# A change to a kernel

A Trainium2 kernel in raw Bass. Each change is traced through the code before it is run; then its result is given, and at the end why.

## The inputs

From the reference program:

~~~python
D_MODEL = 1024
BATCH = 1
SEQ = 256
DEPTH = 2
DEC_BATCH = 8
DEC_SEQ = 4
PAST_LEN = 2048
PAGE_SIZE = 128
N_MIXERS = 2
N_A_LAYERS = (DEPTH + 1) // 2
N_B_LAYERS = DEPTH // 2
S5_GROUP = 16
S5_GROUPS = D_MODEL // S5_GROUP
S5_STATE = 64
S5_DT_MIN = 1e-3
S5_DT_MAX = 1e-1
HG_EXPAND = 128
HG_HEADS = D_MODEL // HG_EXPAND
HG_DK = HG_EXPAND
HG_FDIM = HG_HEADS * HG_DK
HG_DV = D_MODEL // HG_HEADS
HG_CHUNK = 64
PEER_HEADS = 8
PEER_NKEYS = 128
PEER_EXPERTS = PEER_NKEYS * PEER_NKEYS
PEER_TOPK = 16
PEER_DKEY = 256
PEER_HALF = PEER_DKEY // 2
PEER_BLOCK = 256
RMS_EPS = 1e-6
kernel_name = "hybrid_s5_hgrn2_peer_step"
F32 = jnp.float32
~~~

The reference program's inputs, by name, type and shape:

~~~text
x_prompt: float32 [1, 256, 1024]
x_sample: float32 [8, 4, 1024]
state_s5_re: float32 [1, 8, 64, 64]
state_s5_im: float32 [1, 8, 64, 64]
state_hgrn: float32 [1, 8, 8, 128, 128]
norm_mix: float32 [2, 1024]
norm_ffn: float32 [2, 1024]
norm_final: float32 [1024]
s5_lambda_re: float32 [1, 64, 64]
s5_lambda_im: float32 [1, 64, 64]
s5_log_dt: float32 [1, 64]
s5_b_re: float32 [1, 64, 64, 16]
s5_b_im: float32 [1, 64, 64, 16]
s5_c_re: float32 [1, 64, 16, 64]
s5_c_im: float32 [1, 64, 16, 64]
s5_d: float32 [1, 1024]
s5_w_glu: float32 [1, 1024, 2048]
hg_w_in: float32 [1, 1024, 4096]
hg_lower_bounds: float32 [2, 1024]
hg_norm_w: float32 [1, 128]
hg_w_out: float32 [1, 1024, 1024]
peer_w_q: float32 [2, 1024, 2048]
peer_keys1: float32 [2, 128, 128]
peer_keys2: float32 [2, 128, 128]
peer_u: float32 [2, 16384, 1024]
peer_v: float32 [2, 16384, 1024]
~~~

## The kernel

This version passes the check below. Parts that the changes do not touch are left out, as marked.

~~~python
from contextlib import ExitStack
import numpy as np
import concourse.bass as bass
from concourse import mybir
F32 = mybir.dt.float32
F16 = mybir.dt.float16
I32 = mybir.dt.int32
U32 = mybir.dt.uint32
ACT = mybir.ActivationFunctionType
ALU = mybir.AluOpType
AX = mybir.AxisListType
ds = bass.ds
P = 128
D = 1024
KC = D // P
TP, NB, LS = 256, 8, 4
TS = NB * LS
T = TP + TS
TILES = [(0, P), (P, P), (2 * P, TS)]
PAIRS = 32
GH = 16
QC = 4
HH = 8
CH = 64
NCH = TP // CH
PH, NK, TK = 8, 128, 16
RECTS = [(0, 1, 16), (1, 1, 8), (2, 2, 5), (4, 4, 3), (8, 8, 1)]
NC_ = sum(r * c for _, r, c in RECTS)
GT = 8
RING = 4
# ... lines 31 to 34 left out
SC = 16.0
UNSC = 1.0 / (SC * SC)
UA, UB = 72, 96
SEGMENTS = [("glu", 16), ("wq0", 16), ("ua0", UA), ("ub0", NK - UA), ("v0", NK), ("win", 32), ("wout", 8),
            ("wq1", 16), ("ua1", UA), ("ub1", NK - UA), ("v1", NK)]
FIRST, _n = {}, 0
for _name, _c in SEGMENTS:
    FIRST[_name] = _n
# ... lines 43 to 48 left out
N_BLOCKS = dict(SEGMENTS)
ACC = [[(c, 0, 0, T)] for c in range(6)] + \
      [[(0, T, 0, 512 - T), (1, T, 512 - T, 2 * T - 512)], [(2, T, 0, 512 - T), (3, T, 512 - T, 2 * T - 512)]]
class Count:
    def __init__(self, eng, sem):
        self.eng, self.sem, self.n, self.loop = eng, sem, 0, None
    def add(self, ins):
        ins.then_inc(self.sem, 1)
        self.n += 1
        return self.n
    def wait(self, n=None):
        v = self.n if n is None else n
        self.eng.wait_ge(self.sem, v if self.loop is None else v + self.loop)
    def link(self, ins):
        self.add(ins)
        self.wait()
    def enter(self, i, first, per):
        self.start, self.per, self.loop = self.n, per, (i - first) * per
    def leave(self, trips):
        assert self.n - self.start == self.per, (self.n - self.start, self.per)
        self.n, self.loop = self.start + trips * self.per, None
def build(nc, t_in, t_out):
    with ExitStack() as ctx:
        def sb(name, shape, dt=F32):
            return ctx.enter_context(nc.sbuf_tensor(name, shape, dt))
        def sem(name):
            return ctx.enter_context(nc.semaphore(name))
        big = sb("big", [P, NK * T])
        xT = sb("xT", [P, KC, T])
        hT = sb("hT", [P, KC, T])
        hs = sb("hs", [P, 2, KC, T], F16)
# ... lines 80 to 110 stand in the diff
            return big[:, off:off + n]
        loaded = [sem(f"loaded{k}") for k in range(RING)]
        scaled = sem("scaled")
# ... lines 114 to 116 left out
        used = sem("used")
        hs_hi = sem("hs_hi")
        hs_lo = sem("hs_lo")
        s_const = sem("s_const")
# ... lines 121 to 133 left out
        block = ctx.enter_context(nc.Block())
        def zbank(k):
            return ps[:, 4 + k, 0:T]
        def lo_done(eng, name, i, k):
            lo_half_done(eng, name, i, k, 1)
        def lo_half_done(eng, name, i, k, h):
            eng.wait_ge(lo_pool if name in BY_POOL else lo_dve, i * 2 * RING + (2 * (LO_FIRST[name] + k) + h + 1))
        def block_used(eng, name, i, k):
            eng.wait_ge(used, i * 2 * RING + 2 * (FIRST[name] + k + 1))
        def stream_segment(sp, name, before):
            src, trips = t_in[name], N_BLOCKS[name] // RING
            def load(i, k):
                sp.dma_start(ring[:, k, :], src[i * RING + k]).then_inc(loaded[k], 16)
# ... lines 147 to 155 left out
        def split_hi(act, name, i, k):
            i, k = (i, k) if k < RING else (i + 1, k - RING)
            n0 = FIRST[name]
            act.wait_ge(loaded[k], i * 16 + 16 * (n0 // RING + 1))
            scale = SC
            if name in BY_POOL:
                nc.scalar.activation(ring[:, k, :], ring[:, k, :], ACT.Copy, scale=SC).then_inc(scaled, 1)
                act.wait_ge(scaled, i * RING + (LO_FIRST[name] + k + 1))
                scale = 1.0
            for h in range(2):
                if not (n0 == 0 and isinstance(i, int) and i == 0 and k < 2):
                    act.wait_ge(used, i * 2 * RING + (2 * (n0 + k) - 3 + h))
                cols = slice(h * HALF, (h + 1) * HALF)
                nc.scalar.activation(wsp[:, k % 2, 0, cols], ring[:, k, cols], ACT.Copy,
                                     scale=scale).then_inc(hi_ready, 1)
        def split_lo(eng, name, i, k):
            i, k = (i, k) if k < RING else (i + 1, k - RING)
            for h in range(2):
                eng.wait_ge(hi_ready, i * 2 * RING + (2 * (FIRST[name] + k) + h + 1))
                cols = slice(h * HALF, (h + 1) * HALF)
                hi, lo, w = wsp[:, k % 2, 0, cols], wsp[:, k % 2, 1, cols], ring[:, k, cols]
                if name in BY_POOL:
                    nc.gpsimd.tensor_tensor(lo, w, hi, ALU.subtract).then_inc(lo_pool, 1)
                else:
                    nc.vector.scalar_tensor_tensor(out=lo, in0=w, scalar=SC, in1=hi, op0=ALU.mult,
                                                   op1=ALU.subtract).then_inc(lo_dve, 1)
# ... lines 182 to 185 left out
        def per_block(eng, name, split, post, a=0, b=None, ahead=0, following=()):
            trips = N_BLOCKS[name] // RING
            b = trips if b is None else b
            def body(i, first, last):
                for k in range(RING):
                    if split and not (last and k >= 2):
                        split(eng, name, i, k + 2)
                    elif split and k - 2 < len(following):
                        split(eng, following[k - 2], 0, k - 2)
                    post(i, k, first)
# ... lines 196 to 209 left out
        def three_passes(out, slot, c, hi, lo, start, stop, **kw):
            w_hi, w_lo = (wsp[:, slot, f, c * P:(c + 1) * P] for f in range(2))
            nc.tensor.matmul(out, w_hi, hi, start=start, stop=False, **kw)
            nc.tensor.matmul(out, w_hi, lo, start=False, stop=False, **kw)
            return nc.tensor.matmul(out, w_lo, hi, start=False, stop=stop, **kw)
        def project(pe, name, wait_bank, after=None, a=0, b=None, inputs=None):
            def post(i, k, first):
                wait_bank(i, k, first)
                for c in range(KC):
# ... lines 219 to 222 left out
                    mm = three_passes(zbank(k), k % 2, c, hs[:, 0, c, :], hs[:, 1, c, :], c == 0, c == KC - 1)
                    if c % 4 == 3:
                        mm.then_inc(used, 1)
# ... lines 226 to 233 left out
        def x_chunk(eng, k, c):
            if k == 0:
                eng.wait_ge(s_x, 16)
            elif k == 1:
                eng.wait_ge(glu_x, c + 1)
            elif k == 3:
                eng.wait_ge(hg_x, c + 1)
            else:
                eng.wait_ge(pacc[k // 2 - 1], sum(len(ACC[m]) for m in range(c + 1)))
# ... lines 243 to 246 left out
        def norm_act(act, k, following=None):
# ... lines 248 to 252 left out
            nc.scalar.activation(std[:, :], norm_bank(k), ACT.Sqrt, bias=epsc[:, 0:1],
                                 scale=1.0 / D).then_inc(norm_std, 1)
# ... lines 255 to 260 left out
        def norm_pe(pe, k):
            for c in range(KC):
                pe.wait_ge(norm_sq, KC * k + c + 1)
                mm = nc.tensor.matmul(norm_bank(k), ones[:, :], square(c), start=(c == 0), stop=(c == KC - 1))
            mm.then_inc(norm_ss, 1)
# ... lines 266 to 297 left out
        btr = [a.rearrange("p (r m) -> p r m", r=2) for a in (hs_half.bitcast(F32)[:, 0:1024], s5_take(1024))]
# ... lines 299 to 303 left out
        s0 = s5_take(2 * PAIRS * NB).rearrange("p (r q b) -> p r q b", r=2, q=PAIRS)
        sa = [s5_take(2 * PAIRS * NB).rearrange("p (r q b) -> p r q b", r=2, q=PAIRS) for _ in range(2)]
        fin5 = s5_take(2 * PAIRS * 9).rearrange("p (r q b) -> p r q b", r=2, q=PAIRS)
# ... lines 307 to 313 stand in the diff
        s5_in = sem("s5_in")
        s5_s0 = sem("s5_s0")
        s5_exp = sem("s5_exp")
# ... lines 317 to 349 left out
        def s5_params_dve(v, cnt):
# ... lines 351 to 399 left out
            sh = [P, PAIRS, GH]
# ... lines 401 to 422 left out
        def s5_table_dve(v, cnt):
# ... lines 424 to 428 left out
            def products(q, w):
                for k in range(2):
                    sh = [P, 2, q.stop - q.start, w]
# ... lines 432 to 494 left out
        def fill_diag(dst, src, c, done, scale=1.0):
# ... lines 496 to 523 left out
            def body(i, first, last):
                for k in range(8):
                    add_in(i, k, first)
                    if k:
                        mul_out(i, k - 1, first)
                    elif not first:
                        mul_out(i - 1, 7, False)
# ... lines 531 to 558 left out
            def body(i, first, last):
                for k in range(8):
                    x = k // QC
                    if k % QC == 0:
                        pe.wait_ge(s5_trc, i * 4 + 2 * x + 2)
                    if not (first and k < 2):
                        pe.wait_ge(s5_min, i * 16 + 2 * (k - 2) + 2)
                        pe.wait_ge(s5_smp, i * 8 + k - 1)
                    for r in range(2):
                        mm = nc.tensor.matmul(ps[:, 2 + 2 * (k % 2) + r, 0:T], btr[x][:, r, (k % QC) * P:(k % QC + 1) * P],
                                              hT[:, ds(i * 2 + x, 1), :].rearrange("p o t -> p (o t)"),
                                              start=True, stop=True)
                    mm.then_inc(s5_bu, 1)
                    if k >= 3:
                        c_products(i, k - 3, first)
                    elif not first:
                        c_products(i - 1, 5 + k, False)
                    if k in (1, 2):
                        transposes(i, 1, first, k - 1)
                    elif k in (5, 6) and not last:
                        transposes(i + 1, 0, False, k - 5)
# ... lines 580 to 603 left out
            def body(i, first, last):
                for k in range(8):
                    x, q = k // QC, k % QC
                    act.wait_ge(s5_bu, i * 8 + k + 1)
                    nc.scalar.activation(
                        ST[:, :, ds(i * 8 + k, 1), TP:T].rearrange("p r o t -> p r (o t)"),
                        ps[:, 2 + 2 * (k % 2):4 + 2 * (k % 2), TP:T], ACT.Copy).then_inc(s5_smp, 1)
                    if k >= 2:
                        end_of(i, k - 2)
                    elif not first:
                        end_of(i - 1, 6 + k)
                    nxt = (i, 1, first) if x == 0 else (i + 1, 0, False)
                    if q == 0 and not (x and last):
                        fill_b(*nxt)
                    elif q == 1:
                        if not first:
                            act.wait_ge(s5_cs, i * 8 + 4 * x - 4)
                        elif x == 0:
                            act.wait_ge(s5_zc, 2)
                        fill_diag(cdiag[x][:, 0:2, :], craw, i * 2 + x, s5_dc)
                        fill_diag(cdiag[x][:, 2:3, :], craw[:, 0:1, :], i * 2 + x, s5_dc, scale=-1.0)
                    elif q == 3 and not (x and last):
                        copy_b(*nxt)
# ... lines 627 to 629 left out
        def s5_pairs_dve(v, cnt):
# ... lines 631 to 639 left out
            def scan_out(i, k, first):
# ... lines 641 to 652 left out
                nc.vector.tensor_tensor(pout[k % 4][0], zsc[k % 2][:, 0:1, :].to_broadcast(sh),
                                        e_of(pair), ALU.mult).then_inc(s5_mout, 1)
# ... lines 655 to 659 left out
            def body(i, first, last):
                for k in range(8):
                    mul_in(i, k, first)
                    if k:
                        scan_out(i, k - 1, first)
                    elif not first:
                        scan_out(i - 1, 7, False)
                    if k % QC == 0 and not first:
                        y_prompt(i - 1, k // QC)
                    if last and k % 2:
                        s5_sample_step(v, cnt, 0, k // 2)
# ... lines 671 to 692 left out
        def s5_samples_dve(v, cnt):
# ... lines 694 to 699 left out
            v.wait_ge(s5_cs, PAIRS)
# ... lines 701 to 704 left out
            v.wait_ge(s5_end, PAIRS)
# ... lines 706 to 713 left out
        def s5_out_pe(pe):
            pe.wait_ge(s5_min, 2 * PAIRS)
            pe.wait_ge(s5_smp, PAIRS)
            for c in range(KC):
# ... lines 718 to 722 left out
                for q in range(QC):
                    for r in range(2):
                        mm = nc.tensor.matmul(ps[:, 2 + c % 4, 0:TS], cdiag[c % 2][:, r, q * P:(q + 1) * P],
                                              ST[:, r, c * QC + q, TP:T],
                                              start=(q == 0 and r == 0), stop=(q == QC - 1 and r == 1))
                mm.then_inc(s5_y, 1)
# ... lines 729 to 734 left out
        def s5_out_act(act):
            for k in range(2):
                split_hi(act, "glu", 0, k)
            for c in range(KC + 4):
# ... lines 739 to 744 left out
                if c >= 4:
                    act.wait_ge(s5_yp, c - 3)
                    act.wait_ge(s5_yd, c - 3)
                    nc.scalar.activation(hT[:, c - 4, :], hT[:, c - 4, :], ACT.Gelu).then_inc(s5_g, 1)
# ... lines 749 to 756 left out
        def glu_pe(pe):
            pe.wait_ge(s5_min, 2 * PAIRS)
# ... lines 759 to 762 left out
        def glu_act(act):
            act.wait_ge(s5_y, KC)
            def post(i, k, first):
                if k % 2:
# ... lines 767 to 770 left out
                    nc.scalar.activation(sig[m], zbank(k), ACT.Sigmoid, scale=UNSC).then_inc(glu_sig, 1)
            per_block(act, "glu", split_hi, post, ahead=2, following=["wq0"])
        def glu_dve(v):
# ... lines 774 to 776 left out
            def post(i, k, first):
                if k % 2:
# ... lines 779 to 782 left out
                    nc.vector.scalar_tensor_tensor(out=gated[m], in0=zbank(k - 1), scalar=UNSC, in1=sig[m],
                                                   op0=ALU.mult, op1=ALU.mult).then_inc(glu_mul, 1)
                    v.wait_ge(glu_mul, i * 2 + m + 1)
                    x = xT[:, ds(i * 2 + m, 1), :].rearrange("p o t -> p (o t)")
                    nc.vector.tensor_tensor(x, x, gated[m], ALU.add).then_inc(glu_x, 1)
            per_block(v, "glu", split_lo, post, ahead=2)
# ... lines 789 to 795 stand in the diff
            a = bg(o, n)
            o += n
            return a.bitcast(dt) if dt else a
        NS = 3 * NK
        score = bg(UA * T, 2 * PH * NS).rearrange("p (b n) -> p b n", b=2 * PH)
        assert UA * T + 2 * PH * NS <= UB * T
        ksp = take(2 * NK).bitcast(F16).rearrange("p (f n k) -> p f n k", f=2, n=2)
# ... lines 803 to 805 left out
        rest = [take(NK) for _ in range(3)]
# ... lines 807 to 810 left out
        gate = take(3 * P).rearrange("p (j h k) -> p j h k", j=3, h=PH)
# ... lines 812 to 820 left out
        assert o <= NK * T
# ... lines 822 to 827 left out
        pge = [sem(f"peer_gelu{L}") for L in range(2)]
        psh = [sem(f"peer_shift{L}") for L in range(2)]
        pex = [sem(f"peer_exp{L}") for L in range(2)]
        pgt = [sem(f"peer_gate{L}") for L in range(2)]
# ... lines 832 to 841 stand in the diff
        pah = [sem(f"peer_act_hi{L}") for L in range(2)]
        pal = [sem(f"peer_act_lo{L}") for L in range(2)]
        def peer_query_pe(pe, L):
            def scores(i, k, first):
# ... lines 846 to 851 left out
                for j, (t0, w) in enumerate(TILES):
                    for n, (f, m) in enumerate(((0, 0), (1, 0), (0, 1))):
                        mm = nc.tensor.matmul(ps[0:w, k % 2, j * NK:(j + 1) * NK], qsp[k % 2][:, f, t0:t0 + w],
                                              ksp[:, m, k % 2, :], start=(n == 0), stop=(n == 2))
                mm.then_inc(psc[L], 1)
# ... lines 857 to 864 left out
        def peer_query_act(act, L):
# ... lines 866 to 869 left out
            nc.scalar.activation(ksp[:, 0], keysT[:, L], ACT.Copy, scale=SC).then_inc(pkh[L], 1)
            def scores_out(i, k):
                act.wait_ge(psc[L], i * 4 + k + 1)
                nc.scalar.activation(score[:, ds(i * 4 + k, 1), :].rearrange("p o n -> p (o n)"),
                                     ps[:, k % 2, 0:NS], ACT.Copy, scale=UNSC).then_inc(pss[L], 1)
            def post(i, k, first):
# ... lines 876 to 881 left out
                for dst in (q16[k % 2], qsp[k % 2][:, 0, :]):
                    nc.scalar.activation(dst, zbank(k), ACT.Copy, scale=UNSC * SC).then_inc(pq[L], 1)
# ... lines 884 to 897 left out
        def states_out(eng, L):
            for o_ in ((out_s5,), (out_hgp, out_hgs))[L]:
                eng.wait_ge(o_, 16)
# ... lines 901 to 926 left out
        def peer_pairs_dve(v, cnt, L):
            vv = nc.vector
            L_ = cnt.link
            for j, (_, w) in enumerate(TILES):
# ... lines 931 to 933 left out
                for src, dst in ((val, cand), (idf, cidx)):
                    at = 0
                    for a0, na, nb in RECTS:
                        sh = [w, PH, na, nb]
# ... lines 938 to 952 left out
                sh = [w, TK, NC_]
                for h in range(PH):
# ... lines 955 to 957 left out
                    L_(vv.tensor_tensor(e, e, cidx[0:w, h, None, :].to_broadcast(sh), ALU.mult))
                    L_(vv.tensor_reduce(eid[0:w, j, h * TK:(h + 1) * TK], e, AX.X, ALU.add))
                vv.tensor_tensor(gate[0:w, j], sc[0:w, j], sc[0:w, j, :, 0:1].to_broadcast([w, PH, TK]),
                                 ALU.subtract).then_inc(psh[L], 1)
                L_(vv.tensor_copy(eii[0:w, j], eid[0:w, j]))
                cnt.add(vv.tensor_scalar(e12i[0:w, j, 0], eii[0:w, j], 7, None, ALU.arith_shift_right))
                L_(vv.tensor_scalar(e12i[0:w, j, 1], eii[0:w, j], NK - 1, None, ALU.bitwise_and))
                L_(vv.tensor_copy(e12[0:w, j], e12i[0:w, j]))
        def peer_softmax_dve(v, cnt, L):
            vv = nc.vector
            L_ = cnt.link
            for j, (_, w) in enumerate(TILES):
                v.wait_ge(pex[L], j + 1)
                L_(vv.tensor_reduce(sm[0:w, j], gate[0:w, j], AX.X, ALU.add))
                L_(vv.reciprocal(rs[0:w, j], sm[0:w, j]))
                vv.tensor_tensor(gate[0:w, j], gate[0:w, j], rs[0:w, j, :, None].to_broadcast([w, PH, TK]),
# ... lines 974 to 987 stand in the diff
                nc.scalar.activation(gate[0:w, j], gate[0:w, j], ACT.Exp).then_inc(pex[L], 1)
        def peer_tr_pe(pe, L):
            pe.wait_ge(pgt[L], 3)
            pe.wait_ge(pss[L], 2 * PH)
            for j, (t0, w) in enumerate(TILES):
                for m in range(3):
                    src = (e12[0:w, j, m] if m < 2 else gate[0:w, j].rearrange("p h k -> p (h k)"))
                    nc.tensor.transpose(ps[:, m, t0:t0 + w], src, ident[0:w, 0:w]).then_inc(ptr[L], 1)
        def peer_u_pe(pe, L, part, a=0, b=None):
            if part == "ua":
                pe.wait_ge(pq[L], 32)
            off = 0 if part == "ua" else UA
            def free(i, k, first):
                if not (first and part == "ua"):
                    pe.wait_ge(pge[L], i * 4 + (off + k - 3))
            project(pe, f"{part}{L}", free, None, a, b)
# ... lines 1004 to 1011 stand in the diff
                nc.scalar.activation(act3[:, ds(i * RING + (off + k), 1), :].rearrange("p o t -> p (o t)"), zbank(k),
                                     ACT.Gelu, scale=UNSC).then_inc(pge[L], 1)
            per_block(act, f"{part}{L}", split_hi, post, a, b, ahead=2,
# ... lines 1015 to 1104 stand in the diff
                hi, lo = asp[:, k % 2, 0, :], asp[:, k % 2, 1, :]
                for c in range(KC):
                    if c % 4 == 0:
                        lo_half_done(pe, f"v{L}", i, k, c // 4)
                    for bank, col, t0, w in ACC[c]:
                        mm = three_passes(ps[:, bank, col:col + w], k % 2, c, hi[:, t0:t0 + w], lo[:, t0:t0 + w],
                                          first and k == 0 and c < 6, False, skip_group_check=True)
                    if c % 4 == 3:
                        mm.then_inc(used, 1)
            per_block(pe, f"v{L}", None, post)
        def act_block(i, k):
            i, k = (i, k) if k < RING else (i + 1, k - RING)
# ... lines 1117 to 1122 stand in the diff
                    return
                if not (isinstance(i, int) and i == 0 and k < 2):
                    split_hi(act, name, i, k)
                nc.scalar.activation(asp[:, k % 2, 0, :], act_block(i, k), ACT.Copy).then_inc(pah[L], 1)
# ... lines 1127 to 1132 stand in the diff
                nc.vector.tensor_tensor(asp[:, k % 2, 1, :], act_block(i, k), asp[:, k % 2, 0, :],
                                        ALU.subtract).then_inc(pal[L], 1)
            per_block(v, f"v{L}", split, lambda i, k, first: None)
        def peer_x_dve(v, L):
            v.wait_ge(used, 2 * (FIRST[f"v{L}"] + NK))
            for c in range(KC):
                for bank, col, t0, w in ACC[c]:
                    nc.vector.scalar_tensor_tensor(out=xT[:, c, t0:t0 + w], in0=ps[:, bank, col:col + w], scalar=UNSC,
# ... lines 1141 to 1160 left out
        O_ = unit(3)
        ssp = [[bg(U * 5 + 1024 * k + 512 * f, 512).bitcast(F16).rearrange("p (b v) -> p b v", b=NB)
                for f in range(2)] for k in range(2)]
# ... lines 1164 to 1170 stand in the diff
        dec = small[:, 64:64 + 12 * HH].rearrange("p (h c) -> p h c", h=HH)
        sum_h = small[:, 160:160 + 2 * HH - 1]
        rstd_h = bg(U * 7 + 2 * T + HH * P, T)[0:HH, :]
        nwv = sb("nwv", [P, 1])
# ... lines 1175 to 1213 left out
        def hg_masks_pool(g):
            g.wait_ge(x_ready, 2)
            step = [0]
            def L_(ins):
                ins.then_inc(hg_mask, 1)
                step[0] += 1
                g.wait_ge(hg_mask, step[0])
# ... lines 1221 to 1228 left out
            for m, pat in ((s2, [[-LS, NB], [0, LS]]), (bmask[0:TS, :], [[-LS, NB]])):
                L_(nc.gpsimd.affine_select(out=m, in_=m, pattern=pat, base=0, channel_multiplier=1,
                                           compare_op=ALU.is_ge, fill=0.0))
                L_(nc.gpsimd.affine_select(out=m, in_=m, pattern=[[-a, n] for a, n in pat], base=LS - 1,
                                           channel_multiplier=-1, compare_op=ALU.is_ge, fill=0.0))
# ... lines 1234 to 1259 left out
        def hg_evac_act(act, trip, fns):
            def post(i, k, first):
                block_used(act, "win", i, k)
                for dst, fn, scale in fns:
                    ins = nc.scalar.activation(h3(dst)[:, (4 * trip + k) % HH, :],
                                               zbank(k), fn, scale=scale * UNSC)
                ins.then_inc(hg_ev, 1)
            per_block(act, "win", split_hi, post, trip, trip + 1, ahead=2)
        def hg_act(act):
# ... lines 1269 to 1281 left out
            nc.scalar.activation(KM, D1, ACT.Exp, scale=-1.0).then_inc(hg_e, 1)
# ... lines 1283 to 1295 left out
            nc.scalar.activation(qds[:, 0], h3(QI)[:, :, TP:T], ACT.Copy, scale=SC).then_inc(hg_qh, 1)
            act.wait_ge(hg_s0, 16)
            def state_hi(h):
                if h >= 2:
                    act.wait_ge(hg_o, h - 1)
                nc.scalar.activation(ssp[h % 2][0], ss[:, h], ACT.Copy, scale=SC).then_inc(hg_sh, 1)
            state_hi(0)
            for h in range(HH):
# ... lines 1304 to 1306 left out
                for b in range(NB):
                    nc.scalar.activation(ss[:, h, b], ss[:, h, b], ACT.Copy,
                                         scale=dec[:, h, NCH + b:NCH + b + 1]).then_inc(hg_dc, 1)
# ... lines 1310 to 1327 left out
        def hg_dve(v, cnt):
# ... lines 1329 to 1411 left out
            for h in range(HH):
# ... lines 1413 to 1416 left out
                sh = [TS, NB, P]
                tt(vb[h % 2][0:TS], vtok[2][0:TS, None, h * P:(h + 1) * P].to_broadcast(sh),
                   bmask[0:TS, :, None].to_broadcast(sh), ALU.mult).then_inc(hg_vb, 1)
# ... lines 1420 to 1427 left out
            for h in range(HH):
                v.wait_ge(hg_bc, h + 1)
                tt(hT[:, h, :], h3(O_)[:, h, :], ps[:, 4 + h % 4, 0:T], ALU.mult).then_inc(hg_h, 1)
# ... lines 1431 to 1443 left out
        def hg_pe(pe):
# ... lines 1445 to 1447 left out
            for j, (t0, w) in enumerate(TILES):
                if j:
                    pe.wait_ge(hg_tvc, j)
                for h in range(HH):
                    mm = tr(ps[0:w, h // 4, (h % 4) * P:(h % 4 + 1) * P], h3(VT)[:, h, t0:t0 + w], ident[:, :])
                mm.then_inc(hg_tv, 1)
                if j:
                    pe.wait_ge(hg_tkc, j)
                for h in range(HH):
                    mm = tr(ps[0:w, 2 + h // 4, (h % 4) * P:(h % 4 + 1) * P], h3(KD)[:, h, t0:t0 + w], ident[:, :])
                mm.then_inc(hg_tk, 1)
            for j, (t0, w) in enumerate(TILES):
                if j == 2:
                    pe.wait_ge(hg_p, 2)
                for h in range(HH):
                    mm = mm_(ps[0:w, 4 + 2 * (j % 2) + h // 4, (h % 4) * w:(h % 4 + 1) * w],
                             h3(KM)[:, h, t0:t0 + w], h3(QM)[:, h, t0:t0 + w], start=True, stop=True)
                mm.then_inc(hg_s, 1)
            pe.wait_ge(hg_tvc, 3)
            pe.wait_ge(hg_tkc, 3)
            for c in range(NCH):
# ... lines 1469 to 1471 left out
                for h in range(HH):
                    mm = mm_(ps[:, 2 * (c % 2) + h // 4, (h % 4) * P:(h % 4 + 1) * P],
                             ktok[j][r0:r0 + CH, h * P:(h + 1) * P], vtok[j][r0:r0 + CH, h * P:(h + 1) * P],
                             start=True, stop=True)
                mm.then_inc(hg_kv, 1)
# ... lines 1477 to 1483 left out
            for h in range(HH):
# ... lines 1485 to 1497 left out
                for b in range(NB):
# ... lines 1499 to 1501 left out
                    for s_, q_ in ((s_hi, q_hi), (s_hi, q_lo), (s_lo, q_hi)):
                        mm = mm_(ps[:, bank, a:a + LS], s_, q_, start=False, stop=False, skip_group_check=True)
                mm.then_inc(hg_o, 1)
# ... lines 1505 to 1508 left out
                for half in range(2):
                    mm = mm_(ps[:, b0 + half, :], ktok[2][0:TS, h * P:(h + 1) * P],
                             vb[h % 2][0:TS, 4 * half:4 * half + 4, :].rearrange("p b v -> p (b v)"),
                             start=True, stop=True)
                mm.then_inc(hg_kvs, 1)
# ... lines 1514 to 1526 left out
        def _(sp):
            for k, n in enumerate(("lam_re", "lam_im", "log_dt")):
                sp.dma_start(par[:, k, :], t_in[n]).then_inc(s5_in, 16)
# ... lines 1530 to 1541 left out
            for half in range(2):
                c = slice(half * KC // 2, (half + 1) * KC // 2)
                sp.wait_ge(norm_h, 4 * KC + c.stop)
                sp.dma_start(t_out["y"][:, c, :], hT[:, c, :]).then_inc(out_y[half], 16)
            for half in range(2):
                sp.wait_ge(out_y[half], 16)
        @block.gpsimd
        def _(g):
            n = [0]
            def L_(ins):
                ins.then_inc(s_const, 1)
                n[0] += 1
                g.wait_ge(s_const, n[0])
# ... lines 1555 to 1564 stand in the diff
            s5_table_pool(g)
            g.dma_start(s0.rearrange("p r q b -> p (r q b)"), t_in["s5s0"]).then_inc(s5_s0, 16)
            s5_pairs_pool(g)
            g.wait_ge(s5_fin, 4)
# ... lines 1569 to 1574 stand in the diff
            hg_masks_pool(g)
            g.wait_ge(hg_S, 4)
            g.dma_start(t_out["hgp"], sall[3].rearrange("p h v -> p (h v)")).then_inc(out_hgp, 16)
            g.wait_ge(hg_Ss, 8)
# ... lines 1579 to 1590 stand in the diff
            glu_pe(pe)
            for L in range(2):
# ... lines 1593 to 1602 stand in the diff
                    hg_in_pe(pe)
# ... lines 1604 to 1610 stand in the diff
            s5_out_act(act)
            glu_act(act)
            for L in range(2):
                norm_act(act, 2 * L + 1, f"wq{L}")
# ... lines 1615 to 1623 stand in the diff
                    hg_lb_act(act)
                    hg_act(act)
        @block.vector
        def _(v):
# ... lines 1628 to 1634 stand in the diff
            s5_samples_dve(v, cnt)
            glu_dve(v)
            for L in range(2):
                norm_dve(v, cnt, 2 * L + 1)
                peer_topk_dve(v, cnt, L)
# ... lines 1640 to 1649 stand in the diff
                if L == 0:
                    hg_lb_dve(v, cnt)
                    hg_dve(v, cnt)
def host_layout(i):
# ... lines 1654 to 1660 left out
    def states(a):
        b = a.reshape((PAIRS, 2, 64) + a.shape[2:])
        return np.moveaxis(b, 0, 2).reshape((P, PAIRS) + a.shape[2:])
# ... lines 1664 to 1694 left out
def kernel(**inputs):
# ... lines 1696 to 1699 left out
    t_in = {k: nc.dram_tensor("in_" + k, a.shape, mybir.dt.from_np(a.dtype), kind="ExternalInput").ap()
# ... lines 1701 to 1710 left out
~~~

## The check

Each version is built for the chip and then run in the instruction-level simulator with its race detector on. The run must end, and the outputs must be finite and agree with the reference within bounds. A version can fail by a data race, a semaphore race, a deadlock, NaN or inf, wrong values, a read of memory that it has not written, or a refusal by the build. The simulator fills memory that was never written with NaN and refuses most reads of bytes that still belong to an earlier tile.

## Change 1, to the kernel above

~~~diff
--- before.py
+++ after.py
@@ -80,31 +80,25 @@
         ring = sb("ring", [P, RING, BLK])
         wsp = sb("wsp", [P, 2, 2, BLK], F16)
         ident = sb("ident", [P, P])
-        ident_h = sb("ident_h", [P, P], F16)
         ones = sb("ones", [P, P])
-        iota_r = sb("iota_r", [P, NK, GT], F16)
+        iota_h = sb("iota_h", [P, NK], F16)
         iota_c = sb("iota_c", [P, NC_])
         epsc = sb("epsc", [P, 1])
         normw = sb("normw", [P, 5, KC])
         std = sb("std", [P, T])
         keysT = sb("keysT", [P, 2, 2, NK])
         hT_half = hT[:, :, :].rearrange("p c t -> p (c t)").bitcast(F16)
-        neg_i1T, i2T, gate_hi, gate_lo = (hT_half[:, T * k:T * k + T] for k in range(4))
-        gates = hT_half[:, 2 * T:4 * T].rearrange("p (f t) -> p f t", f=2)
-        asp = hT[:, 3:5, :].rearrange("p a t -> p (a t)").bitcast(F16).rearrange("p (s f t) -> p s f t", s=2, f=2)
+        i1d, i2d = (hT_half[:, 2 * T * k:2 * T * (k + 1)].rearrange("p (t d) -> p t d", d=2) for k in range(2))
+        gates = hT_half[:, 4 * T:8 * T].rearrange("p (q f t d) -> p q f t d", f=2, t=GT, d=2)
+        hot1 = [hT_half[:, 8 * T + NK * GT * k:8 * T + NK * GT * (k + 1)].rearrange("p (t j) -> p t j", t=GT)
+                for k in range(2)]
+        asp = hT_half[:, 8 * T:12 * T].rearrange("p (s f t) -> p s f t", s=2, f=2)
         q16 = [hT[:, 4 + k, :] for k in range(2)]
         qsp = [hT[:, 6 + k, :].bitcast(F16).rearrange("p (f t) -> p f t", f=2) for k in range(2)]
         hs_half = hs[:, :, :, :].rearrange("p f c t -> p (f c t)")
-        def spread_buffer(k):
-            n = NK * GT
-            flat = (hs_half[:, n * k:n * k + n] if k < 4 else
-                    hT_half[:, 4 * T + n * (k - 4):4 * T + n * (k - 4) + n])
-            return flat.rearrange("p (j t) -> p j t", t=GT)
-        hot1 = [spread_buffer(k) for k in range(2)]
-        hot2g = [a.rearrange("p (f j t) -> p f j t", f=2, t=GT) for a in
-                 (hs_half[:, 2 * NK * GT:4 * NK * GT], hT_half[:, 4 * T:4 * T + 2 * NK * GT])]
-        spare = sb("spare", [P, NK * GT // 2])
-        hot2 = [spread_buffer(6), spare[:, :].bitcast(F16).rearrange("p (j t) -> p j t", t=GT)]
+        shared = sb("shared", [P, 3 * NK * GT // 2])
+        hot2 = shared[:, 0:NK * GT // 2].bitcast(F16).rearrange("p (t j) -> p t j", t=GT)
+        hot2g = shared[:, NK * GT // 2:3 * NK * GT // 2].bitcast(F16).rearrange("p (f t j) -> p f t j", f=2, t=GT)
         small = sb("small", [P, 256])
         ps = ctx.enter_context(nc.psum_tensor("ps", [P, 8, 512], F32))
         def bg(off, n):
@@ -307,7 +301,7 @@
         zend = s5_take(2 * PAIRS).rearrange("p (r q) -> p r q", r=2)
         zx = s5_take(4 * PAIRS).rearrange("p (m q) -> p m q", m=4)
         assert w0 <= 34816
-        par = sb("par", [P, 16, PAIRS])
+        par = shared[:, 0:16 * PAIRS].rearrange("p (n q) -> p n q", n=16)
         dcol = sb("dcol", [P, KC])
         PR = {n: par[:, i, :] for i, n in enumerate(
             ["lr", "li", "dt", "mag", "ang", "c", "s", "ar", "ai", "zr", "zi", "t0", "t1", "t2", "t3", "t4"])}
@@ -789,7 +783,13 @@
             v.wait_ge(glu_x, KC)
             v.sem_inc(x_ready, 1)
         act3 = big[:, :].rearrange("p (j t) -> p j t", j=NK)
-        UT = (UB - UA) // RING
+        GROUPS = T // GT
+        UBT = (NK - UA) // RING
+        G0 = 2
+        GA = UA + G0 * RING
+        TWO = (UBT - G0) // 2
+        PER = GROUPS // TWO
+        assert G0 + 2 * TWO == UBT and PER * TWO == GROUPS and PER == 6
         o = UB * T
         def take(n, dt=None):
             nonlocal o
@@ -832,10 +832,10 @@
         ptr = [sem(f"peer_tr{L}") for L in range(2)]
         ptc = [sem(f"peer_trc{L}") for L in range(2)]
         poh = [sem(f"peer_onehot{L}") for L in range(2)]
-        pe2 = [sem(f"peer_equal{L}") for L in range(2)]
-        pdf = [sem(f"peer_diff{L}") for L in range(2)]
-        pab = [sem(f"peer_abs{L}") for L in range(2)]
-        phA = [sem(f"peer_hot1_{L}") for L in range(2)]
+        pe1 = [sem(f"peer_equal1_{L}") for L in range(2)]
+        pe2 = [sem(f"peer_equal2_{L}") for L in range(2)]
+        pone = [sem(f"peer_ones{L}") for L in range(2)]
+        pgl = [sem(f"peer_gelu_late{L}") for L in range(2)]
         pG = [sem(f"peer_G{L}") for L in range(2)]
         pmul = [sem(f"peer_mul{L}") for L in range(2)]
         pacc = [sem(f"peer_acc{L}") for L in range(2)]
@@ -974,14 +974,14 @@
                                  ALU.mult).then_inc(pgt[L], 1)
         def peer_gates_dve(v, cnt, L):
             vv = nc.vector
-            L_ = cnt.link
             v.wait_ge(ptr[L], 9)
-            g = ps[:, 2, 0:T]
-            L_(vv.tensor_scalar(gate_hi, g, SC, None, ALU.mult))
-            vv.scalar_tensor_tensor(out=gate_lo, in0=g, scalar=SC, in1=gate_hi, op0=ALU.mult,
+            twice = [P, T, 2]
+            for m, dst in enumerate((i1d, i2d)):
+                vv.tensor_copy(dst, ps[:, m, 0:T, None].to_broadcast(twice)).then_inc(ptc[L], 1)
+            g = ps[:, 2, 0:T].rearrange("p (q t) -> p q t", t=GT)[:, :, :, None].to_broadcast([P, GROUPS, GT, 2])
+            cnt.link(vv.tensor_scalar(gates[:, :, 0], g, SC, None, ALU.mult))
+            vv.scalar_tensor_tensor(out=gates[:, :, 1], in0=g, scalar=SC, in1=gates[:, :, 0], op0=ALU.mult,
                                     op1=ALU.subtract).then_inc(ptc[L], 1)
-            for m, (dst, sign) in enumerate(((neg_i1T, -1.0), (i2T, 1.0))):
-                vv.tensor_scalar(dst, ps[:, m, 0:T], sign, None, ALU.mult).then_inc(ptc[L], 1)
         def peer_exp_act(act, L):
             act.wait_ge(psh[L], 3)
             for j, (_, w) in enumerate(TILES):
@@ -1004,8 +1004,6 @@
         def peer_u_act(act, L, part, a=0, b=None):
             if part == "ua":
                 states_out(act, L)
-            elif a:
-                act.wait_ge(ptr[L], 9)
             off = 0 if part == "ua" else UA
             def post(i, k, first):
                 block_used(act, f"{part}{L}", i, k)
@@ -1015,90 +1013,127 @@
                       following=[f"ub{L}" if part == "ua" else f"v{L}"] * 2)
         def peer_u_dve(v, L, a=0, b=None):
             per_block(v, f"ub{L}", split_lo, lambda i, k, first: None, a, b)
-        GROUPS = T // GT
-        def spread_loop(eng, body, last=False):
-            for x in range(2):
-                body(0, x, True)
-            with eng.Fori(1, GROUPS // 2 - last) as i:
-                for x in range(2):
-                    body(i, x, False)
-            if last:
-                body(GROUPS // 2 - 1, 0, False)
-                body(GROUPS // 2 - 1, 1, False, last=True)
-        def of_tokens(a, i, x):
-            return a[:, None, ds(i * (2 * GT) + x * GT, GT)].to_broadcast([P, NK, GT])
-        def peer_g_act(act, L):
-            act.wait_ge(used, 2 * FIRST[f"v{L}"])
-            def body(i, x, first):
-                act.wait_ge(pdf[L], i * 2 + x + 1)
-                if not first:
-                    act.wait_ge(pG[L], i * 2 + x - 1)
-                nc.scalar.activation(hot1[x].rearrange("p j t -> p (j t)"),
-                                     ps[:, 4 + 2 * x:6 + 2 * x, :].rearrange("p b n -> p (b n)"),
-                                     ACT.Abs).then_inc(pab[L], 1)
-                act.wait_ge(pab[L], i * 2 + x + 1)
-                nc.scalar.activation(hot1[x], hot1[x], ACT.Relu, bias=1.0, scale=-1.0).then_inc(phA[L], 1)
-            spread_loop(act, body)
-        def peer_g_dve(v, L):
+        def two_trips(eng, body, ahead):
+            body(0, True, False)
+            with eng.Fori(1, TWO - ahead) as d:
+                body(d, False, False)
+            if ahead:
+                body(TWO - 1, False, True)
+        def trip_of(d, kk):
+            return d * 2 + (G0 + kk // RING), kk % RING
+        def group_of(kk):
+            return None if kk % RING == RING - 1 else kk // RING * (PER // 2) + kk % RING
+        def tokens_of(d, q):
+            return ds(d * (PER * GT) + q * GT, GT)
+        def peer_ones_pool(g, L):
+            g.wait_ge(ptr[L], 9)
+            nc.gpsimd.memset(act3[:, GA:NK, :].rearrange("p j t -> p (j t)"), 1.0).then_inc(pone[L], 1)
+        def peer_ug_pe(pe, L):
+            name = f"ub{L}"
+            def block(d, kk):
+                i, k = trip_of(d, kk)
+                pe.wait_ge(pge[L], i * RING + (UA + k - 3))
+                for c in range(KC):
+                    if c % 4 == 0:
+                        lo_half_done(pe, name, i, k, c // 4)
+                    mm = three_passes(zbank(k), k % 2, c, hs[:, 0, c, :], hs[:, 1, c, :], c == 0, c == KC - 1)
+                    if c % 4 == 3:
+                        mm.then_inc(used, 1)
+            def group(d, q, first):
+                if first and q == 0:
+                    pe.wait_ge(ptc[L], 3)
+                if not (first and q < 2):
+                    pe.wait_ge(pmul[L], d * PER + (q - 1))
+                pe.wait_ge(poh[L], d * PER + (q + 1))
+                for s in range(GT):
+                    out = ps[:, 2 * (q % 2) + s // 4, (s % 4) * NK:(s % 4 + 1) * NK]
+                    for f in range(2):
+                        mm = nc.tensor.matmul(out, hot1[q % 2][:, s, :], hot2g[:, f, s, :], start=(f == 0),
+                                              stop=(f == 1))
+                mm.then_inc(pG[L], 1)
+            def body(d, first, last):
+                for kk in range(2 * RING):
+                    block(d, kk)
+                    q = group_of(kk)
+                    if q is not None:
+                        group(d, q, first)
+            two_trips(pe, body, 0)
+        def peer_ug_act(act, L):
+            name = f"ub{L}"
+            def body(d, first, last):
+                for kk in range(2 * RING):
+                    i, k = trip_of(d, kk)
+                    if not (last and kk >= 2 * RING - 2):
+                        split_hi(act, name, i, k + 2)
+                    else:
+                        split_hi(act, f"v{L}", 0, kk - (2 * RING - 2))
+                    block_used(act, name, i, k)
+                    nc.scalar.activation(zbank(k), zbank(k), ACT.Gelu, scale=UNSC).then_inc(pgl[L], 1)
+            two_trips(act, body, 1)
+        def peer_ug_dve(v, L):
             vv = nc.vector
+            name = f"ub{L}"
+            pair = [P, GT, NK // 2, 2]
+            def paired(a):
+                return a.rearrange("p t (j d) -> p t j d", d=2)
+            def equal(d, q, first):
+                if not (first and q < 2):
+                    v.wait_ge(pG[L], d * PER + (q - 1))
+                iota = paired(iota_h[:, None, :].to_broadcast([P, GT, NK]))
+                for dst, src, done in ((hot1[q % 2], i1d, pe1), (hot2, i2d, pe2)):
+                    if dst is hot2 and not (first and q == 0):
+                        v.wait_ge(poh[L], d * PER + q)
+                    vv.tensor_tensor(paired(dst), iota, src[:, tokens_of(d, q), None, :].to_broadcast(pair),
+                                     ALU.is_equal).then_inc(done[L], 1)
+            def weigh(d, q, first):
+                if not (first and q == 0):
+                    v.wait_ge(pG[L], d * PER + q)
+                v.wait_ge(pe1[L], d * PER + (q + 1))
+                v.wait_ge(pe2[L], d * PER + (q + 1))
+                n, nq = (d, q) if q < PER else (d + 1, q - PER)
+                gate = gates[:, ds(n * PER + nq, 1)].rearrange("p o f t d -> p (o f t) d")
+                for f in range(2):
+                    ins = vv.tensor_tensor(paired(hot2g[:, f]), paired(hot2),
+                                           gate[:, f * GT:(f + 1) * GT, None, :].to_broadcast(pair), ALU.mult)
+                ins.then_inc(poh[L], 1)
+            def mul(d, q, first):
+                v.wait_ge(pG[L], d * PER + (q + 1))
+                a = act3[:, :, tokens_of(d, q)]
+                vv.tensor_tensor(a, a, ps[:, 2 * (q % 2):2 * (q % 2) + 2, :].rearrange("p b (s j) -> p j (b s)", j=NK),
+                                 ALU.mult).then_inc(pmul[L], 1)
+            def times_gelu(d, kk):
+                i, k = trip_of(d, kk)
+                v.wait_ge(pgl[L], d * (2 * RING) + (kk + 1))
+                a = act3[:, ds(i * RING + (UA + k), 1), :].rearrange("p o t -> p (o t)")
+                vv.tensor_tensor(a, a, zbank(k), ALU.mult).then_inc(pge[L], 1)
+            def body(d, first, last):
+                for kk in range(2 * RING):
+                    i, k = trip_of(d, kk)
+                    if not (last and kk >= 2 * RING - 2):
+                        split_lo(v, name, i, k + 2)
+                    q = group_of(kk)
+                    more = q is not None and not (last and q == PER - 1)
+                    if more:
+                        equal(d, q + 1, first)
+                    if kk:
+                        v.wait_ge(pmul[L], d * PER + (kk // RING * (PER // 2) + min(kk % RING, RING - 1)))
+                        times_gelu(d, kk - 1)
+                    elif not first:
+                        v.wait_ge(pmul[L], d * PER)
+                        times_gelu(d - 1, 2 * RING - 1)
+                    if q is not None:
+                        v.wait_ge(pge[L], d * (2 * RING) + (GA + kk))
+                        mul(d, q, first)
+                    if more:
+                        weigh(d, q + 1, first)
             v.wait_ge(ptc[L], 3)
-            v.wait_ge(pge[L], NK)
-            v.wait_ge(used, 2 * FIRST[f"v{L}"])
-            def mul(i, x):
-                v.wait_ge(pG[L], i * 2 + x + 1)
-                a = act3[:, :, ds(i * (2 * GT) + x * GT, GT)]
-                vv.tensor_tensor(a, a, ps[:, 2 * x:2 * x + 2, :].rearrange("p b (s j) -> p j (b s)", j=NK),
-                                 ALU.mult).then_inc(pmul[L], 1)
-            def equal(i, x, first):
-                i, x = (i, x) if x < 2 else (i + 1, 0)
-                if not first:
-                    v.wait_ge(poh[L], i * 2 + x - 1)
-                vv.tensor_tensor(hot2[x], iota_r[:, :, :], of_tokens(i2T, i, x), ALU.is_equal).then_inc(pe2[L], 1)
-            def body(i, x, first, last=False):
-                if not last:
-                    equal(i, x + 1, first and x == 0)
-                if not first:
-                    v.wait_ge(pG[L], i * 2 + x - 1)
-                v.wait_ge(pe2[L], i * 2 + x + 1)
-                sh = [P, 2, NK, GT]
-                vv.tensor_tensor(hot2g[x], hot2[x][:, None].to_broadcast(sh),
-                                 gates[:, :, None, ds(i * (2 * GT) + x * GT, GT)].to_broadcast(sh),
-                                 ALU.mult).then_inc(poh[L], 1)
-                if x:
-                    mul(i, 0)
-                elif not first:
-                    mul(i - 1, 1)
             equal(0, 0, True)
-            spread_loop(v, body, last=True)
-            mul(GROUPS // 2 - 1, 1)
-        def peer_g_pe(pe, L):
-            pe.wait_ge(ptc[L], 3)
-            pe.wait_ge(pge[L], NK)
-            def difference(i, x, first):
-                i, x = (i, x) if x < 2 else (i + 1, 0)
-                if not first:
-                    pe.wait_ge(pab[L], i * 2 + x - 1)
-                nh = NK // 2
-                for b in range(2):
-                    out = ps[:, 4 + 2 * x + b, :]
-                    nc.tensor.matmul(out, ident_h[:, :], iota_r[:, b * nh:(b + 1) * nh, :], start=True, stop=False)
-                    mm = nc.tensor.matmul(out, ident_h[:, :],
-                                          of_tokens(neg_i1T, i, x)[:, 0:nh, :], start=False, stop=True)
-                mm.then_inc(pdf[L], 1)
-            def body(i, x, first, last=False):
-                if not last:
-                    difference(i, x + 1, first and x == 0)
-                if not first:
-                    pe.wait_ge(pmul[L], i * 2 + x - 1)
-                pe.wait_ge(phA[L], i * 2 + x + 1)
-                pe.wait_ge(poh[L], i * 2 + x + 1)
-                for s in range(GT):
-                    out = ps[:, 2 * x + s // 4, (s % 4) * NK:(s % 4 + 1) * NK]
-                    for f in range(2):
-                        mm = nc.tensor.matmul(out, hot1[x][:, :, s], hot2g[x][:, f, :, s], start=(f == 0), stop=(f == 1))
-                mm.then_inc(pG[L], 1)
-            difference(0, 0, True)
-            spread_loop(pe, body, last=True)
+            weigh(0, 0, True)
+            v.wait_ge(pone[L], 1)
+            v.wait_ge(pge[L], GA)
+            two_trips(v, body, 1)
+            v.wait_ge(pmul[L], GROUPS)
+            times_gelu(TWO - 1, 2 * RING - 1)
         def peer_v_pe(pe, L):
             def post(i, k, first):
                 pe.wait_ge(pal[L], i * RING + k + 1)
@@ -1117,6 +1152,7 @@
             return act3[:, ds(i * RING + k, 1), :].rearrange("p o t -> p (o t)")
         def peer_v_act(act, L):
             act.wait_ge(pmul[L], GROUPS)
+            act.wait_ge(pge[L], NK)
             def split(act, name, i, k):
                 if name != f"v{L}":
                     split_hi(act, name, i, k)
@@ -1127,6 +1163,7 @@
             per_block(act, f"v{L}", split, lambda i, k, first: None, following=["win"] if L == 0 else [])
         def peer_v_dve(v, L):
             v.wait_ge(pmul[L], GROUPS)
+            v.wait_ge(pge[L], NK)
             def split(v, name, i, k):
                 split_lo(v, name, i, k)
                 v.wait_ge(pah[L], i * RING + k + 1)
@@ -1164,7 +1201,7 @@
         qds = bg(U * 5 + 2048, HH * TS).bitcast(F16).rearrange("p (f h t) -> p f h t", f=2, h=HH)
         sq = [bg(U * 7 + T * k, T) for k in range(2)]
         spread_h = bg(U * 7 + 2 * T, HH * P).rearrange("p (h m) -> p h m", h=HH)
-        carry = spare[:, 0:T]
+        carry = shared[:, 0:T]
         lbr = sb("lbr", [P, 2, KC])
         lb, oml = (small[:, 8 * k:8 * k + 8] for k in range(2))
         lt = [small[:, 16 + 8 * k:24 + 8 * k] for k in range(4)]
@@ -1555,10 +1592,9 @@
             L_(nc.gpsimd.memset(ident[:, :], 0.0))
             L_(nc.gpsimd.affine_select(out=ident[:, :], in_=ident[:, :], compare_op=ALU.not_equal, fill=1.0,
                                        base=0, pattern=[[-1, P]], channel_multiplier=1))
-            L_(nc.gpsimd.tensor_copy(ident_h[:, :], ident[:, :]))
             L_(nc.gpsimd.memset(ones[:, :], 1.0))
             L_(nc.gpsimd.memset(epsc[:, :], EPS))
-            L_(nc.gpsimd.iota(iota_r[:, :, :], pattern=[[1, NK], [0, GT]], base=0, channel_multiplier=0,
+            L_(nc.gpsimd.iota(iota_h[:, :], pattern=[[1, NK]], base=0, channel_multiplier=0,
                               allow_small_or_imprecise_dtypes=True))
             L_(nc.gpsimd.iota(iota_c[:, :], pattern=[[1, NC_]], base=0, channel_multiplier=0,
                               allow_small_or_imprecise_dtypes=True))
@@ -1569,6 +1605,7 @@
             g.dma_start(t_out["s5f"], fin5.rearrange("p r q b -> p (r q b)")).then_inc(out_s5, 16)
             peer_query_pool(g, 0)
             split_pool(g, "ua0")
+            peer_ones_pool(g, 0)
             g.wait_ge(x_ready, 2)
             g.dma_start(ss.rearrange("p h b v -> p (h b v)"), t_in["hgs0"]).then_inc(hg_s0, 16)
             split_pool(g, "win")
@@ -1579,12 +1616,13 @@
             g.dma_start(t_out["hgs"], ss.rearrange("p h b v -> p (h b v)")).then_inc(out_hgs, 16)
             peer_query_pool(g, 1)
             split_pool(g, "ua1")
+            peer_ones_pool(g, 1)
             g.wait_ge(out_s5, 16)
             g.wait_ge(out_hgp, 16)
             g.wait_ge(out_hgs, 16)
         @block.tensor
         def _(pe):
-            pe.wait_ge(s_const, 7)
+            pe.wait_ge(s_const, 6)
             norm_pe(pe, 0)
             s5_pairs_pe(pe)
             s5_out_pe(pe)
@@ -1593,10 +1631,10 @@
                 norm_pe(pe, 2 * L + 1)
                 peer_query_pe(pe, L)
                 peer_u_pe(pe, L, "ua")
-                peer_u_pe(pe, L, "ub", 0, UT)
+                peer_u_pe(pe, L, "ub", 0, 1)
                 peer_tr_pe(pe, L)
-                peer_u_pe(pe, L, "ub", UT)
-                peer_g_pe(pe, L)
+                peer_u_pe(pe, L, "ub", 1, G0)
+                peer_ug_pe(pe, L)
                 peer_v_pe(pe, L)
                 norm_pe(pe, 2 * L + 2)
                 if L == 0:
@@ -1604,7 +1642,7 @@
                     hg_pe(pe)
         @block.scalar
         def _(act):
-            act.wait_ge(s_const, 7)
+            act.wait_ge(s_const, 6)
             s5_params_act(act)
             norm_act(act, 0)
             s5_pairs_act(act)
@@ -1615,9 +1653,8 @@
                 peer_query_act(act, L)
                 peer_u_act(act, L, "ua")
                 peer_exp_act(act, L)
-                peer_u_act(act, L, "ub", 0, UT)
-                peer_u_act(act, L, "ub", UT)
-                peer_g_act(act, L)
+                peer_u_act(act, L, "ub", 0, G0)
+                peer_ug_act(act, L)
                 peer_v_act(act, L)
                 norm_act(act, 2 * L + 2, "win" if L == 0 else None)
                 if L == 0:
@@ -1628,7 +1665,7 @@
             cnt = Count(v, dv)
             s5_params_dve(v, cnt)
             v.wait_ge(s_par, 16)
-            v.wait_ge(s_const, 7)
+            v.wait_ge(s_const, 6)
             norm_dve(v, cnt, 0)
             s5_table_dve(v, cnt)
             s5_pairs_dve(v, cnt)
@@ -1640,10 +1677,9 @@
                 peer_pairs_dve(v, cnt, L)
                 peer_u_dve(v, L, 0, 1)
                 peer_softmax_dve(v, cnt, L)
-                peer_u_dve(v, L, 1, UT)
+                peer_u_dve(v, L, 1, G0)
                 peer_gates_dve(v, cnt, L)
-                peer_u_dve(v, L, UT)
-                peer_g_dve(v, L)
+                peer_ug_dve(v, L)
                 peer_v_dve(v, L)
                 peer_x_dve(v, L)
                 norm_dve(v, cnt, 2 * L + 2)
~~~

### Trace

1. Hunks in order.
- Buffers: `ident_h`, `iota_r` and `spare` go. `iota_h` [128,128] F16 and `shared` [128,1536] F32 come. `i1d`, `i2d`, `gates`, `hot1` and `asp` are re-cut in `hT`; `hot2` and `hot2g` lie in `shared`.
- `par` becomes `shared[:, 0:512]`, and `carry` becomes `shared[:, 0:T]`.
- Constants: UBT=14, G0=2, GA=80, TWO=6, GROUPS=36, PER=6.
- Semaphores: `pe1`, `pone`, `pgl` come; `pdf`, `pab`, `phA` go.
- `peer_gates_dve` writes doubled columns.
- The wait on `ptr` in `peer_u_act` goes.
- The spread loop is replaced by `peer_ug_*`, which interleaves ub blocks 80..127 (banks 4-7) with 36 gate groups (banks 0-3).
- `peer_v_act` and `peer_v_dve` also wait `pge >= NK`.
- `s_const` 7 becomes 6, and the calls are reordered.

2. Space. Removed per partition: 256 + 2048 + 2048 + 2048 (`par`) = 6400 bytes. Added: 256 + 6144 = 6400. The total is unchanged.

3. Cuts of `hT_half`, 16T = 4608 halves. `i1d`/`i2d` fill 0..1152. `gates` fills 1152..2304, and 36·2·8·2 = 1152 matches. `hot1` fills 2304..4352 and `asp` 2304..3456. `hot1` lies over `q16` and `qsp`. Could a query still be using those? Vector passes `ptr >= 9` first, and the transposes follow all score matmuls in PE order, which consumed both `qsp` halves. `asp` over `hot1`: both writers first wait `pmul >= 36`, which needs `pG` 36, so the last `hot1` read is over.

4. `par` under `hot2`. Its visible DMA write is the `s5_in` load at the start, and its values belong to the S5 phase. `hot2` is first written after glu, the query and the transposes. Some S5 readers are left out, but each engine enters the peer phase after its S5 code, and Vector's chain passes through PE, Activation and Pool results. `carry` shared bytes with the old second `hot2` in the same phases.

5. Constants. Pool's `L_` calls are now ident memset, affine_select, ones, epsc, iota_h, iota_c: six. The three waits say 6.

6. `peer_ones_pool` fills blocks 80..127 over the end of `score` and all the scratch from block 96. Is scratch still read? `ptr` reaches 9 after the last transpose; those wait `pgt >= 3`, hence Vector's top-k, pairs and softmax. State DMAs sourced from `big`: `pgt` needs `pex`, issued by Activation after `peer_u_act(ua)` with `states_out`. Activation writes only blocks up to 79 directly, so the removed `ptr` wait protected writes that no longer occur; blocks 72..79 hit only `score`, whose reader finished before `psh` 3. Pool comes here after `split_pool("ua0")`, so nothing behind it is needed by the transposes.

7. `peer_gates_dve`. Two copies and one scalar_tensor_tensor give `ptc` 3; the hi half is linked before the lo half reads it. Each instruction has one PSUM tensor, and index values up to 127 are exact in F16. PE waits `ptc >= 3` before group 0 overwrites banks 0-1; bank 2 waits with it.

8. Patterns. `paired(...)` has three free dims, [8][64][2], as many as the removed [2,128,8] operand. `gate` rearranges (o f t) with strides 32, 16, 2, which merge, since 8·2 = 16. `mul` merges b and s because 4·128 = 512. All hot operands of matmul are unit-step F16.

9. Hand-over of splits. Activation's trip 1 of ub splits ahead to relative blocks 8 and 9; `peer_ug_act` at d=0, kk=0 has i=2 and splits k=2, block 10. The last trip, d=5, i=12..13, splits v blocks 0 and 1 at kk=6,7, which `peer_v_act` skips for i=0, k<2. Vector omits its last two splits, and v does its own. The hidden end of `per_block` is relied on for (a,b) sub-ranges such as (1,2), a shape the win call also uses.

10. First trip, deadlock question. Vector pre-issues `equal(0,0)`, `weigh(0,0)` (poh=1), then waits `pone` 1 and `pge` 80, which Activation supplies. kk=0: `split_lo` of block 82 needs `used` for block 80; PE needs `pge >= 77`. Group 0 needs poh 1, then pG=1; `mul(0)` gives pmul=1, `weigh(1)` gives poh=2. kk=1: PE block 81, group 1 with poh 2; Vector `times_gelu(0)` needs pgl 1, pge=81. kk=2: group 2 needs pmul >= 1 and poh >= 3, the latter from Vector's kk=1. kk=4: PE block 84 needs `pge >= 81`, already met at kk=1. Vector's `split_lo` there waits only for PE block 84. No cycle appears.

11. Middle trip d=2, kk=0. PE block 96 waits 93; Vector finished relative gelu 14 in the previous trip, so pge is 80+15 = 95. `times_gelu(1,7)` waits pgl 16 and makes pge 96. `mul` waits 16+80+0 = 96, exact. PE group (2,0) waits pmul >= 11, so group 10's bank pair is free, the same parity as group 12. `weigh(1,6)` used n=2, nq=0, the right gate.

12. Read-modify-write of `act3`. At kk=1,2,3,4,5,6,7 the `pmul` waits before `times_gelu` are d·6 + 1,2,3,3,4,5,6, equal to the muls issued. Each mul in turn waits for every earlier gelu product. Multiplying ones by G and by gelu in either order gives each cell exactly both factors; blocks below 80 hold gelu already and receive only G.

13. One-hot buffers. `equal(q)` waits `pG >= q-1`, freeing `hot1[q%2]`; `hot2` waits `poh >= q`; `hot2g` waits `pG >= q`. Only the second product in `weigh` increments, but VectorE's queue is strict FIFO, and the next user waits on that later instruction. With PER=6 even, parity carries across trips.

14. PSUM. Activation rewrites `zbank(k)` in place in fp32 after `block_used`; Vector reads after `pgl`; PE returns after `pge`. The Trainium skill's PSUM page forbids two engines in one bank × quadrant at once, and these waits separate them. `pge` has two incrementers, but Vector's begin only after `pge >= 80`, Activation's last.

15. End. d=5 does kk 0..7 with no `equal`/`weigh` for group 36. Afterwards pmul 36 is awaited, the last gelu gives pge 128, and v waits for both. PE's v writes into banks 0-5 wait on `pal`, behind those.

16. Weighing. No fault was found. The riskiest new access is the crossed in-place update of `act3` by `mul` and `times_gelu`, closed by `v.wait_ge(pge[L], d * (2 * RING) + (GA + kk))` and the matching `pmul` wait. What remains is unprinted S5 users of `par`. The forecast is a pass.

Verdict before the run: it passes the check (chance of passing: 85 in 100).

### Result

The version passed the check. It also gave the right result on a Trainium2 chip.

## Why change 1 passed

A near version failed with a data race:

~~~text
RaceCondition: Single-core race (core 0)
READ(big) without proper synchronization with prior op WRITE(big) which is DVE instruction #1007, but this READ is only synchronized with DVE instructions through #1006.
Prior Instruction I-12991 : DVE TensorTensor wait:S[peer_G0]>=3 out=[dt.float32@big_set+16:[[36864, 128], [288, 128], [1, 8]]] in=[dt.float32@big_set+16:[[36864, 128], [288, 128], [1, 8]], dt.float32@ps_set:[[4096, 128], [1, 128], [128, 8]]] op=AluOpType.mult  update:S[peer_mul0]++1
[cut]
~~~

From that version to this one:

~~~diff
--- before.py
+++ after.py
@@ -1117,8 +1117,8 @@
                         equal(d, q + 1, first)
                     if kk:
-                        if q is not None and not (first and q == 0):
-                            v.wait_ge(pmul[L], d * PER + q)
+                        v.wait_ge(pmul[L], d * PER + (kk // RING * (PER // 2) + min(kk % RING, RING - 1)))
                         times_gelu(d, kk - 1)
                     elif not first:
+                        v.wait_ge(pmul[L], d * PER)
                         times_gelu(d - 1, 2 * RING - 1)
                     if q is not None:
@@ -1133,4 +1133,5 @@
             v.wait_ge(pge[L], GA)
             two_trips(v, body, 1)
+            v.wait_ge(pmul[L], GROUPS)
             times_gelu(TWO - 1, 2 * RING - 1)
         def peer_v_pe(pe, L):
~~~

Vector updates `act3` in place in two crossing patterns. `mul` writes 8 token columns of all 128 rows; `times_gelu` then reads one row across all 288 columns. The rule is that a same-engine read after write on the Vector engine, with no explicit drain between, needs a semaphore. It comes from the Trainium skill's Vector engine page (the per-op DRAIN does not make it safe), and the message enforces it.

The near version waited on `pmul` only where `q is not None`. At kk=3, `group_of` returns None, so `times_gelu(0, 2)` followed `mul(0, 2)` without a wait. The message's prior write waits `peer_G0 >= 3` and starts at column 16, which is `mul(0, 2)`. The reader is cut off. It is likely `times_gelu(0, 2)`, which reads row 82 and so meets columns 16 to 23.

The passing line waits `d * PER + (kk // RING * (PER // 2) + min(kk % RING, RING - 1))`, which is 3 at d=0, kk=3. The near version also lacked `v.wait_ge(pmul[L], d * PER)` at later kk=0 and the final `pmul[L], GROUPS` wait. kk=7 leaves kk=0 and the tail with no newer mul, but neither kk=7 nor they had a wait for group 5 of the trip.

The near version on a chip: not run. The same page measured that one intervening Vector op removed the stale read, and several intervene here.

The trace in hindsight. Step 12 decided it: its list 1,2,3,3,4,5,6 recounts correctly against the muls issued, including the 3 at kk=3 that the near version lacked. Step 12 starts at kk=1; step 11 treats the kk=0 case but names only the `pgl` wait, while step 15 covers the tail.

Step 10 is false in "waits only for PE block 84": `split_lo` waits on `hi_ready`; Activation's `split_hi` for block 86 holds the `used` wait, and also one on `loaded[k]`.

Step 9 rested on the left-out end of `per_block`, step 4 on left-out users of `par`. The pass on simulator and chip settles both doubts for these inputs.

To carry over. When in-place updates on the Vector engine cross by row and by column, check that every read waits on the completion count of the last crossing write, above all in the loop slots that issue no new write, at the trip boundary and after the loop.
